# A change to a kernel

A Trainium2 kernel in Tile. Each change is traced through the code before it is run; then its result is given, and at the end why.

## The inputs

From the reference program:

~~~python
D_MODEL = 1024
BATCH = 1
SEQ = 512
DEPTH = 1
CHUNK = 64
Q_BLOCK = 128
GDN_HEADS = 4
GDN_HEAD_DIM = 128
GDN_WIDTH = GDN_HEADS * GDN_HEAD_DIM
GDN_CONV = 4
SB_HEADS = 8
SB_HEAD_DIM = 64
SB_WIDTH = SB_HEADS * SB_HEAD_DIM
SC_GROUPS = 8
SC_WIDTH = 512
SC_CONV = 3
N_BRANCH = 3
BRANCH_WIDTH = 512
D_FF = 4 * D_MODEL
EPS = 1e-6
_SIZES = (3 * GDN_WIDTH,
          GDN_WIDTH,
          GDN_HEADS,
          GDN_HEADS,
          3 * SB_WIDTH,
          SC_WIDTH,
          SC_WIDTH,
          SC_WIDTH,
          N_BRANCH * D_MODEL)
IN_PROJ_WIDTH = sum(_SIZES)
SPLIT_POINTS = tuple(int(s) for s in np.cumsum(_SIZES)[:-1])
DEPTH_2 = 2
N_A_LAYERS = max(1, DEPTH_2 // 2)
N_B_LAYERS = DEPTH_2 - N_A_LAYERS
SSM_GROUP = 16
SSM_GROUPS = D_MODEL // SSM_GROUP
SSM_STATE = 64
STEP_MIN = 1e-3
STEP_MAX = 1e-1
N_HEADS = 16
QK_NOPE_DIM = 64
QK_ROPE_DIM = 32
QK_DIM = QK_NOPE_DIM + QK_ROPE_DIM
V_DIM = 64
Q_LORA_RANK = 384
KV_LORA_RANK = 256
ROPE_THETA = 10000.0
def setup_inputs(seed=0):
    out = dict(first_inputs(seed))
    for name, value in second_inputs(seed + 1).items():
        if name != "x":
            out[name + "_2"] = value
    return out
def setup_inputs(seed=0):
    import zlib
    import numpy as np
    out = dict(_drawn_inputs(seed))
    spreads = {}
    factors = {'gdn_norm_w': 7.394,
     'norm_mix_post': 3.52,
     'norm_ffn_pre': 3.852,
     'norm_ffn_post': 4.439,
     'mix_norm_2': 8.0,
     'ffn_norm_2': 4.333,
     'ssm_lambda_re_2': 64.0,
     'ssm_lambda_im_2': 32.416,
     'ssm_log_step_2': 20.327,
     'ssm_b_re_2': 31.357,
     'ssm_b_im_2': 34.733,
     'ssm_c_re_2': 34.672,
     'ssm_c_im_2': 40.939,
     'kv_in_norm_2': 8.0,
     'mla_kv_a_norm_2': 8.0,
     'mla_k_nope_norm_2': 8.0,
     'mla_k_rope_norm_2': 8.0,
     'mla_q_a_norm_2': 8.0,
     'mla_q_nope_norm_2': 8.0,
     'mla_q_rope_norm_2': 8.0}
    for name, (base, spread) in spreads.items():
        noise = np.random.default_rng([zlib.crc32(name.encode()), seed]).standard_normal(out[name].shape)
        drawn = base * np.exp(spread * noise) if base else spread * noise
        out[name] = jnp.asarray(drawn.astype(out[name].dtype))
    for name, factor in factors.items():
        out[name] = (out[name] * factor).astype(out[name].dtype)
    return out
~~~

## The kernel

This version passes the check below. Parts that the changes do not touch are left out, as marked.

~~~python
import math
from contextlib import ExitStack, contextmanager
import numpy as np
import concourse.bass as bass
import concourse.tile as tile
from concourse import mybir
F32 = mybir.dt.float32
F32R = mybir.dt.float32r
I32 = mybir.dt.int32
ALU = mybir.AluOpType
AF = mybir.ActivationFunctionType
AX = mybir.AxisListType
P = 128
T = 512
D = 1024
KB = D // P
# ... lines 17 to 43 left out
POOL_SPLITS = ("w_gdn",)
# ... lines 45 to 61 left out
class Stream:
    RAW, SUB = 1024, 512
    def __init__(self, kern, name, plan, eng=None, first=RAW):
        self.k, self.name, self.plan, self.eng, self.first = kern, name, plan, eng, first
        self.src = kern.ins[name]
        assert sum(w for w, _ in plan) == self.src.shape[1]
# ... lines 68 to 77 left out
    def next(self):
        k = self.k
        if self.pos >= self.raw_end:
            n, _ = self.ahead(self.RAW if self.pos else self.first, self.src.shape[1])
            self.raw_base, self.raw_end = self.pos, self.pos + n
            self.raw = k.wp.tile([P, n], F32, name="wraw", tag="wraw", bufs=3, padded_shape=[P, self.RAW])
            k.nc.sync.dma_start(out=self.raw, in_=self.src[:, self.pos:self.raw_end])
        if self.pos >= self.end:
            n, blocks = self.ahead(self.SUB, self.raw_end)
            self.base, self.end = self.pos, self.pos + n
            raw = self.raw[:, self.pos - self.raw_base:self.end - self.raw_base]
            self.hi = k.wp.tile([P, n], F32R, name="whi", tag="whi", bufs=4, padded_shape=[P, self.SUB])
            self.lo = k.wp.tile([P, n], F32R, name="wlo", tag="wlo", bufs=4, padded_shape=[P, self.SUB])
            if all(g is None for _, _, g in blocks):
                k.split(self.hi, self.lo, raw, self.eng)
            else:
                for o, w, g in blocks:
                    s = slice(o, o + w)
                    if g is None:
                        k.split(self.hi[:, s], self.lo[:, s], raw[:, s], self.eng)
                    else:
                        k.split_scaled(self.hi[:, s], self.lo[:, s], raw[:, s], g)
        w = self.plan[self.i][0]
        s = slice(self.pos - self.base, self.pos - self.base + w)
        self.pos += w
        self.i += 1
        return self.hi[:, s], self.lo[:, s]
class Kern:
    def __init__(self, ctx, tc, ins, out, dbg=None):
# ... lines 107 to 110 left out
        self.cp = ctx.enter_context(tc.tile_pool(name="cp", bufs=1))
        self.wp = ctx.enter_context(tc.tile_pool(name="wp", bufs=3))
        self.dp = ctx.enter_context(tc.tile_pool(name="dp", bufs=1, space=bass.MemoryType.DRAM))
        self.sp = ctx.enter_context(tc.tile_pool(name="sp", bufs=2))
    GLOBAL = {"h": 16, "x": 8}
    @contextmanager
    def phase(self, name, banks, **slots):
        with self.tc.tile_pool(name=name, bufs=1) as pool, \
                self.tc.tile_pool(name=name + "_ps", bufs=1, space=bass.MemoryType.PSUM) as pp:
            self.pool, self.slots, self.pp, self.banks = pool, slots, pp, banks
            yield
    def slot(self, tag, dt=F32, name=None):
        if tag in self.GLOBAL:
            pool, n = self.cp, self.GLOBAL[tag]
        else:
            pool, n = self.pool, self.slots[tag]
        return pool.tile([P, T], dt, name=name or tag, tag=tag, bufs=n)
    def tmp(self, tag=None, dt=F32, shape=(P, T), bufs=2):
        if tag is None:
            return self.slot(self.ttag, dt)
        return self.sp.tile(list(shape), dt, name=tag, tag=tag, bufs=bufs)
    def ps(self, kind="d"):
        return self.pp.tile([P, T], F32, name="ps_" + kind, tag="ps_" + kind, bufs=self.banks[kind])
    def pieces(self, k, a, b):
        per = T // (a * b)
        t = [self.tmp() for _ in range(-(-k // per))]
# ... lines 137 to 148 left out
    def last_on(self, eng):
        return self.last[eng.engine]
    def pump(self, side, n=1):
        nc = self.nc
        fore = dict(self.last)
        with ExitStack() as ctx:
            for eng in (nc.vector, nc.scalar, nc.tensor, nc.gpsimd):
                if eng.engine in fore:
                    ctx.enter_context(self.tc.issue_after(fore[eng.engine]))
            for _ in range(n):
                next(side, None)
        fore[nc.gpsimd.engine] = self.last[nc.gpsimd.engine]
        self.last = fore
    def tt(self, out, a, b, op, eng=None):
        self.note((eng or self.nc.vector).tensor_tensor(out=out, in0=a, in1=b, op=op))
    def ts(self, out, a, s1, op0, s2=None, op1=None, eng=None):
        kw = {} if op1 is None else {"op1": op1}
        (eng or self.nc.vector).tensor_scalar(out=out, in0=a, scalar1=s1, scalar2=s2, op0=op0, **kw)
    def stt(self, out, a, s, b, op0, op1, eng=None):
        (eng or self.nc.vector).scalar_tensor_tensor(out=out, in0=a, scalar=s, in1=b, op0=op0, op1=op1)
    def act(self, out, a, fn=AF.Copy, **kw):
        self.note(self.nc.scalar.activation(out, a, fn, **kw))
    def split(self, hi, lo, src, eng=None):
        self.act(hi, src)
        self.tt(lo, src, hi.bitcast(F32), ALU.subtract, eng)
    def split_scaled(self, hi, lo, src, scale):
        self.act(hi, src, scale=scale)
        self.stt(lo, src, scale, hi.bitcast(F32), ALU.mult, ALU.subtract)
# ... lines 177 to 183 left out
    def pair_out(self, hi, lo, n, v, p):
# ... lines 185 to 194 left out
        for h in range(2):
            hs = slice(h * 256, h * 256 + 256)
# ... lines 197 to 207 left out
    def stream(self, name, width=P, gain=None, **kw):
        eng = self.nc.gpsimd if name in POOL_SPLITS else None
        n = self.ins[name].shape[1] // width
        return Stream(self, name, [(width, gain and gain(i)) for i in range(n)], eng, **kw)
# ... lines 212 to 220 left out
    def dense_step(self, ps, st, x, k, nk):
        for p in ps:
            wh, wl = st.next()
            self.passes(p[:wh.shape[-1]], [(wh, wl) + tuple(x)], start=(k == 0), stop=(k == nk - 1))
    def dense_into(self, ps, st, xs, start=True, stop=True):
        nk = len(xs)
        for k in range(nk):
            wh, wl = st.next()
# ... lines 229 to 231 left out
    def rsqrt(self, m, shape, tag="", out=None, k=1):
        y = self.tmp("rq_y" + tag, shape=shape)
        a = self.tmp("rq_a" + tag, shape=shape)
        yi = y.bitcast(I32)
        self.ts(yi, m.bitcast(I32), 1, ALU.logical_shift_right, -1, ALU.bitwise_xor)
# ... lines 237 to 246 left out
    def sq_acc(self, acc, src, first, eng=None):
        if first:
            self.act(acc, src, AF.Square)
        else:
            sq = self.tmp()
            self.act(sq, src, AF.Square)
            self.tt(acc, acc, sq, ALU.add, eng)
# ... lines 254 to 270 left out
    def rms_cols(self, accs, offset=None):
# ... lines 272 to 278 left out
        rs = self.cp.tile([P, 4], F32, name="rs_cols", tag="rs_cols", bufs=2)
        return self.rsqrt(m, (P, 4), out=rs, k=32)
    def keep_warm(self, n):
        if n:
            ps = self.ps("d")
            with self.tc.issue_after(self.last_on(self.nc.tensor)):
                for _ in range(n):
                    self.note(self.nc.tensor.matmul(ps[:, 0:P], lhsT=self.ones, rhs=self.ident, start=True, stop=True))
    def spread_ps(self, cols):
        ps = self.ps("s")
        for c in range(4):
            self.note(self.nc.tensor.transpose(ps[:, c * P:(c + 1) * P], cols[:, c:c + 1].to_broadcast([P, P]),
                                               self.ident))
        return ps
    def spread(self, cols):
        out = self.cp.tile([P, T], F32, name="rsb", tag="rsb", bufs=1)
        self.act(out, self.spread_ps(cols))
        return out
    def load_constants(self):
        nc = self.nc
        self.cst = self.cp.tile([P, 5 * P], F32, name="cst")
        self.cols = self.cp.tile([P, NCOLS], F32, name="cols")
        self.rows = self.cp.tile([P, NROWS], F32, name="rows")
        nc.scalar.dma_start(out=self.cols, in_=self.ins["cols"])
        self.ident = self.cst[:, 0:P]
        self.upper = self.cst[:, P:2 * P]
        self.cumneg = self.cst[:, 2 * P:3 * P]
        self.mstrict = self.cst[:, 3 * P:4 * P]
        self.minclT = self.cst[:, 4 * P:5 * P]
        self.ones = self.cp.tile([P, P], F32, name="ones")
# ... lines 309 to 314 stand in the diff
        acc = self.tmp("acc")
        for k in range(KB):
            x.append(self.slot("gp" if k < 6 else "gm", name="xin"))
            nc.scalar.dma_start(out=x[k], in_=self.ins["x"][:, k * T:(k + 1) * T])
        warm = self.ps("s")
        for _ in range(12):
            self.mm(warm[:, 0:P], self.ones, self.ones)
        st = self.gdn_stream = self.stream("w_gdn", first=512)
        ps = self.gdn_first = [self.ps("p") for _ in range(4)]
# ... lines 324 to 333 left out
    def conv_block(self, ps, scale, taps, ntap, out):
# ... lines 335 to 337 left out
        for d in range(1, ntap):
            self.stt(out[:, d:], x[:, :T - d], taps[ntap - 1 - d], out[:, d:], ALU.mult, ALU.add)
    def gdn_project(self):
        tiles = {}
        st, first = self.gdn_stream, self.gdn_first
        for part in "kqv":
            for h in range(4):
                blk = {"q": 0, "k": 4, "v": 8}[part] + h
# ... lines 346 to 349 left out
                self.act(t, c, AF.Silu)
                tiles[part, h] = t
        self.gdn = dict(tiles=tiles)
    def gdn_decay(self):
        ps = self.dense(self.stream("w_ab", 8), self.xs, M=8)
        abT = self.tmp()[:8]
        self.act(abT, ps[:8])
# ... lines 357 to 367 stand in the diff
        self.nc.vector.reciprocal(out=beta, in_=e)
        a = self.tmp("g_a", shape=H)
        self.tt(a, ab[:, :, 0:4], self.row("dt_bias").unsqueeze(1).to_broadcast(list(H)), ALU.add)
        s = self.tmp("g_s", shape=H)
# ... lines 372 to 387 stand in the diff
        self.act(t, x, AF.Abs)
        self.act(t, t, AF.Exp, scale=-1.0)
        self.act(t, t, AF.Ln, bias=1.0)
        self.stt(out, x, 0.0, t, ALU.max, ALU.add)
    def gdn_chunk_prep(self, c):
        nc, G = self.nc, self.gdn
        cs = slice(c * P, (c + 1) * P)
        H4 = [P, 4, P]
        v3 = lambda t: t.rearrange("p (h n) -> p h n", h=4)
        bc = lambda t: t[:, c, :].unsqueeze(2).to_broadcast(H4)
        def tok(part):
            ps = self.ps("p")
            for h in range(4):
                nc.tensor.transpose(ps[:, h * P:(h + 1) * P], G["tiles"][part, h][:, cs], self.ident)
# ... lines 402 to 408 left out
        for h in range(4):
            self.mm(pG[:, h * P:(h + 1) * P], G["g"][:, c, h:h + 1].to_broadcast([P, P]), self.upper)
        t1 = self.slot("gp", name="t1")
        self.tt(v3(t1), v3(pG), bc(G["G"]), ALU.subtract)
        eGb = self.slot("gp", name="eGb")
        self.act(eGb, pG, AF.Exp)
        gl = self.tmp("gl", shape=(P, 4), bufs=4)
        nc.vector.tensor_copy(out=gl, in_=v3(eGb)[:, :, P - 1])
        kdf = self.tmp("kdf", shape=(P, 4))
        self.act(kdf, v3(t1)[:, :, P - 1], AF.Exp)
        dA = self.slot("gp", name="dA")
        self.tt(v3(dA), v3(t1), self.mstrict.unsqueeze(1).to_broadcast(H4), ALU.add)
        self.act(dA, dA, AF.Exp, scale=-1.0)
        self.tt(v3(dA), v3(dA), bc(G["beta"]), ALU.mult)
        dT = self.slot("gl", name="dT")
        self.tt(v3(dT), v3(t1), self.minclT.unsqueeze(1).to_broadcast(H4), ALU.add)
# ... lines 425 to 434 left out
        rc = lambda i: y[:, 4 * i:4 * i + 4].unsqueeze(2).to_broadcast(H4)
# ... lines 436 to 440 left out
        self.tt(v3(kd), v3(kt), kdf.unsqueeze(2).to_broadcast(H4), ALU.mult, nc.gpsimd)
# ... lines 442 to 448 left out
        self.tt(v3(vb), v3(tok("v")), bc(G["beta"]), ALU.mult)
        pa, pq = self.ps("p"), self.ps("p")
        for h in range(4):
            hs = slice(h * P, (h + 1) * P)
# ... lines 453 to 457 left out
        I4 = self.ident.unsqueeze(1).to_broadcast(H4)
        I2 = self.ident.unsqueeze(1).to_broadcast([P, 2, P])
        v2 = lambda t: t.rearrange("p (h n) -> p h n", h=2)
        mk = lambda l: self.lmask[l - 1].unsqueeze(1).to_broadcast(H4)
        L = self.slot("gm", name="L")
        self.tt(v3(L), v3(A), mk(1), ALU.mult, nc.gpsimd)
        self.tt(v3(L), I4, v3(L), ALU.subtract)
        R = self.slot("gm", name="R")
        self.nc.vector.transpose(out=R, in_=L)
        for l in range(2, N_LEVELS + 1):
# ... lines 468 to 472 left out
            half = [slice(g * 2 * P, g * 2 * P + 2 * P) for g in range(2)]
            def product(a, b, g):
                ps = self.ps("p")[:, 0:2 * P]
                for h in range(2):
                    hs = slice((2 * g + h) * P, (2 * g + h + 1) * P)
                    self.mm(ps[:, h * P:h * P + P], a[:, hs], b[:, hs])
                return ps
            for g, c_ in enumerate(half):
                self.tt(v2(E[:, c_]), I2, v2(product(Al, R, g)), ALU.subtract)
# ... lines 482 to 489 left out
        return dict(kT=kT, kd=kd, qd=qd, vb=vb, aq=aq, R=R, gl=gl)
    def gdn_chunk_step(self, c, w, S):
        nc, G = self.nc, self.gdn
        H4 = [P, 4, P]
        v3 = lambda t: t.rearrange("p (h n) -> p h n", h=4)
        hs = [slice(h * P, (h + 1) * P) for h in range(4)]
        if S is not None:
# ... lines 497 to 500 left out
            self.tt(v3(X), v3(pk), G["beg"][:, c, :].unsqueeze(2).to_broadcast(H4), ALU.mult)
            self.tt(X, w["vb"], X, ALU.subtract)
# ... lines 503 to 510 left out
        if c < 3:
# ... lines 512 to 517 left out
            else:
                Sg = self.slot("gs", name="Sg")
                self.tt(v3(Sg), v3(S), w["gl"].unsqueeze(2).to_broadcast(H4), ALU.mult, nc.gpsimd)
# ... lines 521 to 533 left out
        self.tt(v3(on), v3(po), ro.unsqueeze(2).to_broadcast(H4), ALU.mult)
# ... lines 535 to 537 left out
        cs = slice(c * P, (c + 1) * P)
        for h in range(4):
            self.stt(self.ya[h][:, cs], pt[:, hs[h]], self.col("gdn_norm"), self.sgate[h][:, cs],
# ... lines 541 to 552 left out
    def gdn_core(self):
        lm = [self.slot("x", name="lmask") for _ in range(2)]
        for i in range(2):
            n = min(4, N_LEVELS - 4 * i) * P
            self.nc.scalar.dma_start(out=lm[i][:, 0:n], in_=self.ins["lmask"][:, i * T:i * T + n])
        self.lmask = [lm[i // 4][:, (i % 4) * P:(i % 4 + 1) * P] for i in range(N_LEVELS)]
        self.ya = [self.slot("y", name="ya") for _ in range(4)]
# ... lines 560 to 564 left out
    def short_conv(self):
        st = self.stream("w_sc")
        self.yc = []
        rsb2 = self.cp.tile([P, T], F32, name="rsb2", tag="rsb2", bufs=1)
# ... lines 569 to 581 left out
    def gates(self):
        st = self.stream("w_gates")
        self.gsc = [self.dp.tile([P, T], F32, name=f"gsc{i}") for i in range(24)]
        for i in range(24):
# ... lines 586 to 589 left out
            yield
    def stick_breaking(self, side):
        nc = self.nc
        cn = self.cp.tile([P, 2 * P], F32R, name="cumr")
# ... lines 594 to 613 left out
        self.yb = [(self.slot("x", F32R, name="ybh"), self.slot("x", F32R, name="ybl")) for _ in range(4)]
# ... lines 615 to 621 left out
        next(side)
        with self.tc.issue_after(pre):
            self.sb_units(stages, st, qk, V, side)
    def sb_units(self, stages, st, qk, V, side):
        n = len(stages)
        live = {}
        for i in range(n + 2):
            next(side, None)
            if i % 3 == 1:
                next(side, None)
# ... lines 632 to 638 left out
            if 2 <= i and i % 2:
                m, _, u = stages[i - 2]
                self.sb_out(m, u, V, (live.pop(i - 3), live.pop(i - 2)))
        for _ in side:
            pass
    def sb_qk(self, st):
        H = (slice(0, 64), slice(64, 128))
# ... lines 646 to 654 left out
        for h, r in enumerate(H):
            o = H[1 - h]
# ... lines 657 to 659 left out
            self.tt(q[o], t[0][r], q[r].bitcast(F32), ALU.subtract)
            for d in (r, o):
                self.act(kh[d], t[1][r])
            for d in (r, o):
                self.tt(kl[d], t[1][r], kh[r].bitcast(F32), ALU.subtract)
# ... lines 665 to 669 left out
    def sb_scores(self, par, u, qk):
        q, kh, kl = qk[par]
        tq = slice(u * 256, u * 256 + 256)
        nb = u + 1
        z = [self.ps("p") for _ in range(nb)]
        for i in range(2 * nb):
            ks = slice(i * P, (i + 1) * P)
# ... lines 677 to 730 left out
    def merge(self):
# ... lines 732 to 738 left out
        after = self.last_on(self.nc.scalar)
# ... lines 740 to 759 left out
        for k in range(KB):
            self.nc.scalar.dma_start(out=old[k], in_=self.ins["x"][:, k * T:(k + 1) * T])
# ... lines 762 to 770 left out
    def post_norm(self, wo, accs, gain, old, gain_next, keep=True, offset=None, warm=(0, 0)):
# ... lines 772 to 775 left out
        rsb = self.cp.tile([P, T], F32, name="rsb", tag="rsb", bufs=1)
# ... lines 777 to 810 left out
    def ffn_relu2(self, x, hs, gain_post, gain_next, side):
# ... lines 812 to 815 left out
        offset = self.cp.tile([P, 4], F32, name="rs2", tag="rs2", bufs=1)
        self.stt(offset, self.rms_sums, EPS / D, self.rms_sums, ALU.mult, ALU.mult)
        accs = []
        part = [self.slot("part") for _ in range(KB)]
        NQ = FF1_PARTS
        for qt in range(NQ):
            f = self.inter(32 // NQ)
            for j in range(32 // NQ):
                ps = first.pop(0) if first else self.dense(s1, hs)
                r = self.tmp()
                self.act(r, ps, AF.Relu)
# ... lines 827 to 833 stand in the diff
                    self.act(part[m], ps)
                else:
                    self.tt(part[m], ps, part[m], ALU.add)
                self.pump(side)
                if qt == NQ - 1:
                    self.sq_accs(accs, part[m], m)
        for _ in side:
            pass
        return self.post_norm(part, accs, gain_post, x, gain_next, offset=offset, warm=(10, 8))
    def ffn_swiglu(self, layer, x, gain, last=False):
# ... lines 844 to 847 left out
        for half in range(2):
# ... lines 849 to 859 left out
            for m in range(KB):
                ps = self.dense(s2, f)
                if last and half == 1:
                    o = self.tmp()
                    self.tt(o, ps, x[m], ALU.add)
                    self.nc.sync.dma_start(out=self.out[:, m * T:(m + 1) * T], in_=o)
                else:
                    self.tt(x[m], ps, x[m], ALU.add)
        return x
    def small(self, n=1):
        if self.sm_left < n:
            self.sm_tile = self.slot("sy", name="small")
            self.sm_left = 16
# ... lines 873 to 890 stand in the diff
        self.stt(r, n, -0.693359375, xc, ALU.mult, ALU.add)
        self.stt(r, n, 2.12194440e-4, r, ALU.mult, ALU.add)
        self.ts(q, r, 1.0 / math.factorial(8), ALU.mult)
        for i in range(7, 0, -1):
            self.stt(q, q, 1.0 / math.factorial(i), r, ALU.add, ALU.mult)
        self.ts(q, q, 1.0, ALU.add)
# ... lines 897 to 904 stand in the diff
    def sincos(self, sin, cos, phi, k):
        M = 12582912.0
        self.ts(k, phi, 1.0 / (2.0 * math.pi), ALU.mult, M, ALU.add)
        self.ts(k, k, M, ALU.subtract)
        for c in TWO_PI:
            self.stt(phi, k, -c, phi, ALU.mult, ALU.add)
        self.ts(phi, phi, 3.1415925, ALU.min, -3.1415925, ALU.max)
# ... lines 912 to 915 left out
    def s5_prepare(self):
        nc = self.nc
        self.sm_left = 0
        yield
        par = self.cp.tile([P, 4 * 32], F32, name="s5par")
        nc.scalar.dma_start(out=par, in_=self.ins["s5par"])
        lr, li, ls, self.s5d = (par[:, i * 32:(i + 1) * 32] for i in range(4))
        self.rho = self.cp.tile([P, 32], F32, name="rho")
        pw = self.cp.tile([P, 2 * 32], F32, name="s5pw")
# ... lines 925 to 934 stand in the diff
        phi, kk, sn, cs = ph[0][:, 0:256], ph[0][:, 256:], ph[1][:, 0:256], ph[1][:, 256:]
        self.tt(phi[:, 0:32], li, step, ALU.mult)
        for j in range(1, 8):
            self.ts(phi[:, j * 32:(j + 1) * 32], phi[:, 0:32], float(2 ** (j + 1)), ALU.mult)
        self.sincos(sn, cs, phi, kk)
        self.tt(ar, dec, cs[:, 0:32], ALU.mult)
        self.tt(ai, dec, sn[:, 0:32], ALU.mult)
        yield
        den, fr, fi, am, rd = (self.small() for _ in range(5))
        self.tt(den, lr, lr, ALU.mult)
        self.tt(t1, li, li, ALU.mult)
        self.tt(den, den, t1, ALU.add)
        nc.vector.reciprocal(out=rd, in_=den)
        self.ts(am, ar, -1.0, ALU.add)
        self.tt(fr, am, lr, ALU.mult)
        self.tt(t1, ai, li, ALU.mult)
        self.tt(fr, fr, t1, ALU.add)
        self.tt(fr, fr, rd, ALU.mult)
        self.tt(fi, ai, lr, ALU.mult)
        self.tt(t1, am, li, ALU.mult)
        self.tt(fi, fi, t1, ALU.subtract)
        self.tt(fi, fi, rd, ALU.mult)
        self.s5m = [self.dp.tile([P, 7 * T], F32, name=f"s5m{b}") for b in range(8)]
        self.s5z4 = [[self.slot("sz") for _ in range(7)]]
        for zb in self.s5z4:
# ... lines 960 to 1010 stand in the diff
            zv = z.rearrange("p (a s h k) -> p a s h k", a=4, s=4, h=2)
# ... lines 1012 to 1024 stand in the diff
            for a in range(4):
                nc.tensor.transpose(pt[:, a * P:(a + 1) * P], Z[part][:, a * P:(a + 1) * P], self.ident)
# ... lines 1027 to 1033 stand in the diff
            for part in range(2):
                self.mm(pk[:, cs_], CZ[part][:, cs_], Z[part][:, cs_], start=(part == 0), stop=(part == 1))
        lt = zb[4]
        lv = lt.rearrange("p (a n) -> p a n", a=4)
        pv = pk.rearrange("p (a n) -> p a n", a=4)
        for i in range(4):
            r = slice(32 * i, 32 * i + 32)
            self.act(lv[r, :, 0:32 * (i + 1)], pv[r, :, (3 - i) * 32:])
        yield
        pl = self.ps("p")
        for a in range(4):
            nc.tensor.transpose(pl[:, a * P:(a + 1) * P], lt[:, a * P:(a + 1) * P], self.ident)
        L = self.slot("so", name="s5L")
        for a in range(4):
            g = m * 4 + a
# ... lines 1049 to 1073 stand in the diff
        self.ones0 = self.pool.tile([P, P], F32, name="ones0", tag="ones0", bufs=1)
        self.nc.gpsimd.memset(self.ones0, 1.0)
        self.nc.gpsimd.memset(self.ones0[:, 0:1], 0.0)
        self.s5u = [self.dp.tile([P, T], F32, name=f"s5u{m}") for m in range(KB)]
        self.s5z = [self.dp.tile([P, T], F32, name=f"s5z{m}") for m in range(KB)]
        U, z = [], []
        w = {}
# ... lines 1081 to 1126 left out
    def s5_matrices(self, m, tag, js):
        mats = [self.slot(tag) for j in js]
        for t, j in zip(mats, js):
            self.nc.scalar.dma_start(out=t, in_=self.s5m[m][:, j * T:(j + 1) * T])
        return mats
    def s5_scan(self, m, U):
        nc = self.nc
        A = [slice(a * P, (a + 1) * P) for a in range(4)]
        (BR, BI), (ER, EI) = self.s5_matrices(m, "matB", (1, 2)), self.s5_matrices(m, "matE", (5, 6))
        pr, pi = self.ps("p"), self.ps("p")
        for a in A:
            self.mm(pr[:, a], BR[:, a], U[:, a])
        for a in A:
            self.mm(pi[:, a], BI[:, a], U[:, a])
        br, bi, t1, t2 = (self.slot("sa", name=n) for n in ("s5br", "s5bi", "s5t1", "s5t2"))
        self.tt(br, pr, ER, ALU.mult)
        self.tt(t1, pi, EI, ALU.mult)
        self.tt(br, br, t1, ALU.add, nc.gpsimd)
        self.tt(bi, pi, ER, ALU.mult)
        self.tt(t2, pr, EI, ALU.mult)
        self.tt(bi, bi, t2, ALU.subtract, nc.gpsimd)
# ... lines 1148 to 1151 left out
        for o, i_ in ((sr, br), (si, bi)):
            nc.vector.tensor_tensor_scan(out=o, data0=rho, data1=i_, initial=0.0, op0=ALU.mult, op1=ALU.add)
        return ER, EI, sr, si
    def s5_states(self, ER, EI, sr, si):
        nc = self.nc
        v4 = lambda t: t.rearrange("p (a c) -> p a c", a=4)
        Xr, Xi, t1, t2 = (self.slot("sx", name=n) for n in ("s5Xr", "s5Xi", "s5t1", "s5t2"))
# ... lines 1159 to 1164 left out
        self.tt(f(t1), f(EI), f(si), ALU.mult)
        self.tt(g(Xr), g(Xr), f(t1), ALU.subtract, nc.gpsimd)
        self.tt(g(Xi), f(ER), f(si), ALU.mult)
        self.tt(f(t2), f(EI), f(sr), ALU.mult)
        self.tt(g(Xi), g(Xi), f(t2), ALU.add, nc.gpsimd)
        return Xr, Xi
    def s5_out(self, m, U, Xr, Xi):
        nc = self.nc
        v4 = lambda t: t.rearrange("p (a c) -> p a c", a=4)
        A = [slice(a * P, (a + 1) * P) for a in range(4)]
        L, CR, CI = self.s5_matrices(m, "matC", (0, 3, 4))
        py = self.ps("s")
# ... lines 1177 to 1188 left out
    def rope_tables(self):
        nc = self.nc
        sh = [P, 4, 16]
        posi = self.tmp("m_posi", dt=I32, shape=(P, 4))
# ... lines 1193 to 1196 left out
        self.tt(w[0], pos.unsqueeze(2).to_broadcast(sh), self.row("inv_freq").unsqueeze(1).to_broadcast(sh), ALU.mult)
        self.sincos(w[1], w[2], w[0], w[3])
        tabs = {}
        for nm in ("q", "k"):
            g = self.row(nm + "_rope")
            t = self.cp.tile([P, 4, 4, 16], F32, name="rope_" + nm)
            for i, (src, half) in enumerate(((w[2], 0), (w[1], 1), (w[1], 0), (w[2], 1))):
                gb = g[:, half * 16:half * 16 + 16].unsqueeze(1).to_broadcast(sh)
# ... lines 1205 to 1207 left out
    def rope(self, out, x, tab, sh):
        n = math.prod(sh[1:])
        t = [self.tmp() for _ in range(-(-n // 128))]
        names = "abcd"[:len(sh) - 1]
        dims = {c: s for c, s in zip(names, sh[1:])}
        per = T // n
        t = [t[i // per][:, i % per * n:(i % per + 1) * n].rearrange(
            f"p ({' '.join(names)}) -> p {' '.join(names)}", **dims) for i in range(4)]
# ... lines 1216 to 1220 left out
        self.tt(out[..., 0:16], t[0], t[1], ALU.subtract)
# ... lines 1222 to 1232 left out
    def latent_scale(self, accs, sizes, name):
# ... lines 1234 to 1242 left out
        out = self.cp.tile([P, 2, n, 4], F32, name="ls_" + name)
        yv = y.rearrange("p (i c) -> p i c", i=n)
        self.tt(out[:, 0], yv, self.rs.unsqueeze(1).to_broadcast([P, n, 4]), ALU.mult)
        self.tt(out[:, 1], out[:, 0], out[:, 0], ALU.mult)
        return [(out[:, 0, i], out[:, 1, i]) for i in range(n)]
    def mla(self, x):
        nc = self.nc
        tabs = self.rope_tables()
        wide = self.cp.tile([P, T], F32, name="rsb2", tag="rsb2", bufs=1)
# ... lines 1252 to 1254 left out
        st = Stream(self, "w_mla_a", [(w, self.col("kv_in", k)) for k in range(KB) for w in widths]
                    + [(P, self.col("mix1", k)) for _ in range(3) for k in range(KB)])
        first = self.dense_group(st, hs, "ddp")
        self.rs = self.rms_cols([self.pre_acc])
        self.rs2 = self.cp.tile([P, 4], F32, name="rs2", tag="rs2", bufs=1)
# ... lines 1260 to 1272 left out
        self.tt(krt, pt[:, 0:P].rearrange("p (c n) -> p c n", c=4), r[1][0].unsqueeze(2).to_broadcast(s3), ALU.mult)
        krope = self.cp.tile(s3, F32, name="krope")
        self.rope(krope, krt, lambda i: tabs["k"][:, i], [P, 4, 16])
        sa = st
        plans = dict(k=[(256, None)] * 2, q=[(384, None)] * 3, o=[(P, None)] * 16)
        plans["v"] = plans["k"]
        st = Stream(self, "w_heads", [b for part in HEADS_ORDER for b in plans[part[0]]], nc.gpsimd)
        heads = [{} for _ in range(4)]
        copy_k = lambda x: nc.gpsimd.tensor_copy(out=x, in_=krope.unsqueeze(2).to_broadcast([P, 4, 4, 32]))
        tab_q = lambda i: tabs["q"][:, i].unsqueeze(2).to_broadcast([P, 4, 4, 16])
        make = dict(k=lambda t: self.mla_tokens(t, st, lat["kv"], 64, copy_k),
# ... lines 1284 to 1286 left out
        def more(n):
            for part in (next(order) for _ in range(n)):
                g = int(part[1])
                if part[0] == "o":
                    yield from self.mla_wo(outs[g], st, x)
                else:
                    t = heads[g][part[0]] = []
                    yield from make[part[0]](t)
                    yield
        for _ in more(MLA_EARLY):
            pass
        lat["q"] = self.mla_latent([self.dense(sa, hs, kind="z") for _ in range(3)], "q_a")
        lat["q"] = (lat["q"][0], self.latent_scale((lat["q"][1],), (3 * P,), "q")[0])
        for _ in more(MLA_FIRST - MLA_EARLY):
# ... lines 1301 to 1304 left out
        for n in range(32 + MLA_AHEAD):
            if n < 32:
                g, l, u = units[n]
                if n % 8 == 0:
                    parts = (6 - MLA_FIRST, 4, 4, 1)[g]
                    total = sum(MLA_PIECES[p[0]] for p in HEADS_ORDER[done:done + parts])
                    done, side, taken = done + parts, more(parts), 0
# ... lines 1312 to 1322 left out
            if n < 24 or n >= 24 + MLA_AHEAD:
                for _ in range(round(total * MLA_PACE[n % 8]) - taken):
                    next(side, None)
                taken = max(taken, round(total * MLA_PACE[n % 8]))
        for _ in more(1):
            pass
        return x
    def mla_wo(self, os_, st, x):
        for m in range(KB):
            ps = self.dense(st, os_)
            self.tt(x[m], ps, x[m], ALU.add)
            yield
    def token_major(self, st, lat, width):
        w = [st.next() for _ in lat]
        per = T // width
        for c in range(4):
            if c % per == 0:
                ps = self.ps("d")
            cs = slice(c * P, (c + 1) * P)
            o = ps[:, c % per * width:(c % per + 1) * width]
            self.passes(o, [(lat[i][0][:, cs], lat[i][1][:, cs]) + w[i] for i in range(len(lat))])
            yield c, o
    def mla_tokens(self, head, st, latent, nq, rot):
        nc = self.nc
        cl, (r, r2) = latent
        tok = self.pool.tile([P, 4, 4, 96], F32, name="tok", tag="tok", bufs=4)
        parts = [(0, 64)] if nq == 64 else [(0, 64), (64, 96)]
        n = len(parts)
        sh = [P, n, 4, 4]
        ssq = self.tmp(f"m_ssq{n}", shape=sh)
        for c, ps in self.token_major(st, cl, 4 * nq):
# ... lines 1354 to 1359 left out
            yield
        m = self.tmp(f"hs_m{n}", shape=sh)
        for i, (lo, hi) in enumerate(parts):
            self.stt(m[:, i], ssq[:, i], 1.0 / (hi - lo), r2.unsqueeze(2).to_broadcast([P, 4, 4]), ALU.mult, ALU.mult)
        self.ts(m, m, EPS, ALU.add)
        y = self.rsqrt(m.rearrange("p i c h -> p (i c h)"), (P, 16 * n), f"h{n}")
        s = self.tmp(f"hs_s{n}", shape=sh)
        yv = y.rearrange("p (i c h) -> p i c h", i=n, c=4)
        for i in range(n):
            self.tt(s[:, i], yv[:, i], r.unsqueeze(2).to_broadcast([P, 4, 4]), ALU.mult)
        yield
        scaled = lambda i, w: s[:, i].unsqueeze(3).to_broadcast([P, 4, 4, w])
# ... lines 1372 to 1375 left out
        yield
# ... lines 1377 to 1379 left out
    def mla_values(self, head, st, latent):
        cl, (r, r2) = latent
        for c, ps in self.token_major(st, cl, 256):
            head.append(self.slot("v", F32R, name="v"))
            self.value_split(head[c], ps, r[:, c:c + 1])
            yield
    def mla_qk(self, l, q, k):
        qk = []
        for src, gcol in ((q, "qk_q"), (k, "qk_k")):
# ... lines 1389 to 1394 left out
            self.stt(lo, pt[:96], gc, hi.bitcast(F32), ALU.mult, ALU.subtract)
# ... lines 1396 to 1400 left out
    def mla_probs(self, u, qk, wide):
        nc = self.nc
        (qh, ql), (kh, kl) = qk
        sc = 1.0 / math.sqrt(96)
        nb = u + 1
        z = [self.ps("z") for _ in range(nb)]
        p = [self.slot("mp") for _ in range(nb)]
        mx = self.tmp("a_mx", shape=(P, 2), bufs=4)
        sm = self.tmp("a_sm", shape=(P, 2), bufs=4)
        cols = []
        for a, (b, c0) in enumerate(self.mla_place(u)):
# ... lines 1412 to 1414 left out
            ts_ = slice(i * P, (i + 1) * P)
            self.passes(z[b][:, c0:c0 + N], [(qh[:, ts_], ql[:, ts_], kh[:, 0:N], kl[:, 0:N])])
            cs = slice(c0, c0 + n)
            cols.append((b, cs))
            if a == 0:
                nc.gpsimd.memset(p[b][:, c0 + n:c0 + n + P], 0.0)
            nc.vector.tensor_tensor_reduce(out=p[b][:, cs], in0=z[b][:, cs], in1=wide[:, 4 * P - n:], scale=1.0,
                                           scalar=-3e38, op0=ALU.add, op1=ALU.max, accum_out=mx[:, a:a + 1])
        self.ts(mx, mx, -sc, ALU.mult)
        for a, (b, cs) in enumerate(cols):
            self.act(p[b][:, cs], p[b][:, cs], AF.Exp, scale=sc, bias=mx[:, a:a + 1], accum_out=sm[:, a:a + 1])
        nc.vector.reciprocal(out=sm, in_=sm)
        for a, (b, cs) in enumerate(cols):
            self.ts(p[b][:, cs], p[b][:, cs], sm[:, a:a + 1], ALU.mult, eng=nc.gpsimd if a else None)
        return p
    def mla_turn(self, u, p):
        place = self.mla_place(u)
        hl = []
        for b in range(u + 1):
            pt = self.ps("p")
            for j in (2 * b, 2 * b + 1):
                for a, (bi, c0) in enumerate(place):
                    oo = j % 2 * 256 + a * P
                    self.nc.tensor.transpose(pt[:, oo:oo + P], p[bi][:, c0 + j * P:c0 + (j + 1) * P], self.ident)
# ... lines 1439 to 1447 left out
    def dump_blocks(self, name, tiles):
        if name in self.dbg:
            for h, tl in enumerate(tiles):
# ... lines 1451 to 1454 left out
                self.nc.sync.dma_start(out=self.dbg[name][:, h * T:(h + 1) * T], in_=tl)
    def build(self):
        self.load_constants()
        with self.phase("mix", dict(d=3, p=4, s=1), qkv=12, gl=12, gp=6, gm=6, gs=5, y=8, t=4, tg=1):
# ... lines 1459 to 1468 left out
            self.mark("sb")
            self.stick_breaking(self.gates())
            self.dump_blocks("ya", self.ya)
            self.dump_blocks("yb", self.yb)
            self.dump_blocks("yc", self.yc)
            self.mark("merge")
            wo, accs, old = self.merge()
# ... lines 1476 to 1482 stand in the diff
        with self.phase("s5", dict(d=4, p=3, s=1), ut=4, U=5, matB=4, matE=6, matC=6, sa=6, sb=4, sx=7, rf=2, zz=6, t=4):
            self.mark("s5")
            x = self.s5_layer(x, hs)
            self.dump_blocks("x3", x)
        with self.phase("ffn2", dict(d=6, s=2), f=22, t=8):
            self.mark("ffn2")
            x = self.ffn_swiglu(0, x, "ffn0")
            self.dump_blocks("x4", x)
        with self.phase("mla", dict(d=2, z=2, p=3, s=1), c=10, v=8, os=4, mp=7, pt=8, tm=3, t=3):
# ... lines 1492 to 1497 stand in the diff
def lay(w):
    k, m = w.shape
    return w.reshape(k // P, P, m // P, P).transpose(1, 2, 0, 3)
def first_group(w, n):
    return np.concatenate([w[:, :n].transpose(0, 2, 1, 3).reshape(P, -1), w[:, n:].reshape(P, -1)], 1)
def host_arrays(inp):
    f = np.float32
# ... lines 1505 to 1507 left out
    A["x"] = x.T.reshape(KB, P, T).transpose(1, 0, 2).reshape(P, KB * T)
# ... lines 1509 to 1534 left out
    pairs = lambda t: t.reshape(32, 2, 64, -1).transpose(1, 2, 0, 3).reshape(P, -1)
    ls = np.repeat(sq["ssm_log_step_2"][0][:, None], 64, 1)
    d = sq["ssm_d_2"][0].reshape(32, 32)
    A["s5par"] = np.concatenate([pairs(sq["ssm_lambda_re_2"][0]), pairs(sq["ssm_lambda_im_2"][0]), pairs(ls),
                                 np.tile(d.T, (4, 1))], 1)
    A["s5b"] = np.concatenate([pairs(sq["ssm_b_re_2"][0]), pairs(sq["ssm_b_im_2"][0])], 1)
    tr = lambda t: pairs(t.transpose(0, 2, 1))
# ... lines 1542 to 1551 left out
    parts = dict(k=kvb[:, 0], v=kvb[:, 1], q=qb, o=wo)
    parts = [parts[part[0]][int(part[1])] for part in HEADS_ORDER]
    A["w_heads"] = np.concatenate(parts, 1)
    A["pos"] = sq["positions_2"][0].reshape(4, P).T
# ... lines 1556 to 1560 left out
    vec = lambda v: v.reshape(-1, P).T
# ... lines 1562 to 1568 left out
    put("ffn1", vec(sq["ffn_norm_2"][1]))
# ... lines 1570 to 1590 left out
def kernel(**inputs):
# ... lines 1592 to 1597 left out
    out = nc.dram_tensor("out", (P, KB * T), F32, kind="ExternalOutput").ap()
# ... lines 1599 to 1601 left out
    got = r.results[0]["out"].reshape(P, KB, T)
    return np.ascontiguousarray(got.transpose(2, 1, 0).reshape(1, T, D))
~~~

## The check

Each version is built for the chip and then run in the instruction-level simulator with its race detector on. The run must end, and the outputs must be finite and agree with the reference within bounds. A version can fail by a data race, a semaphore race, a deadlock, NaN or inf, wrong values, a read of memory that it has not written, or a refusal by the build. The simulator fills memory that was never written with NaN and refuses most reads of bytes that still belong to an earlier tile. Tile gives a tile its slot at its first write; tiles of one tag take their slots in the order in which the code first writes them, while other ready work may be reordered; a deadlock over slots is found when the kernel is built.

## Change 1, to the kernel above

~~~diff
--- before.py
+++ after.py
@@ -309,6 +309,16 @@
         nc.vector.memset(self.ones, 1.0)
         warm = self.cp.tile([P, 1], F32, name="warm")
         self.act(warm, self.ones[:, 0:1])
+        self.pad(self.cp, 112)
+        self.slot("h")
+        for _ in range(2):
+            self.cp.tile([P, 4], F32, name="rs_cols", tag="rs_cols", bufs=2)
+        self.gdn_small = {n: self.cp.tile([P, 4, w], F32, name=n) for n, w in
+                          (("ab", 8), ("beta", 4), ("gdecay", 4), ("gcum", 4), ("beg", 4))}
+        self.pad(self.cp, 16)
+    def pad(self, pool, n):
+        self.pads = getattr(self, "pads", 0) + 1
+        pool.tile([P, n], F32, name=f"pad{self.pads}", bufs=1)
     def first_norm(self):
         nc = self.nc
         self.xs, x = [], []
@@ -357,11 +367,11 @@
         pt = self.ps("s")
         for c in range(4):
             self.nc.tensor.transpose(pt[:, c * 8:(c + 1) * 8], abT[:, c * P:(c + 1) * P], self.ident[:8, :8])
-        ab = self.cp.tile([P, 4, 8], F32, name="ab")
+        ab = self.gdn_small["ab"]
         self.tt(ab, pt[:, 0:32].rearrange("p (c h) -> p c h", c=4),
                 self.rs.unsqueeze(2).to_broadcast([P, 4, 8]), ALU.mult)
         H = (P, 4, 4)
-        beta = self.cp.tile(list(H), F32, name="beta")
+        beta = self.gdn_small["beta"]
         e = self.tmp("g_e", shape=H)
         self.act(e, ab[:, :, 4:8], AF.Exp, scale=-1.0)
         self.ts(e, e, 1.0, ALU.add)
@@ -372,16 +382,16 @@
         self.softplus(s, a, self.tmp("g_t", shape=H))
         ea = self.tmp("g_ea", shape=(P, 4))
         self.act(ea, self.row("a_log"), AF.Exp)
-        g = self.cp.tile(list(H), F32, name="gdecay")
+        g = self.gdn_small["gdecay"]
         self.tt(g, s, ea.unsqueeze(1).to_broadcast(list(H)), ALU.mult)
         self.ts(g, g, -1.0, ALU.mult)
         pg = self.ps("s")
         self.mm(pg[:, 0:16], self.upper, g.rearrange("p c h -> p (c h)"))
-        G = self.cp.tile(list(H), F32, name="gcum")
+        G = self.gdn_small["gcum"]
         self.act(G.rearrange("p c h -> p (c h)"), pg[:, 0:16])
         eG = self.tmp("eG", shape=H)
         self.act(eG, G, AF.Exp)
-        beg = self.cp.tile(list(H), F32, name="beg")
+        beg = self.gdn_small["beg"]
         self.tt(beg, beta, eG, ALU.mult)
         self.gdn.update(beta=beta, g=g, G=G, beg=beg)
     def softplus(self, out, x, t):
@@ -827,7 +837,7 @@
                 self.stt(r, ps, 0.0, r, ALU.max, ALU.mult)
                 self.split(f[j][0], f[j][1], r)
                 if qt or j > 2:
-                    self.pump(side, 2 if j % 4 == 3 else 1)
+                    self.pump(side)
             for m in range(KB):
                 ps = self.dense(s2, f)
                 if qt == 0:
@@ -873,18 +883,14 @@
         o = (16 - self.sm_left) * 32
         self.sm_left -= n
         return self.sm_tile[:, o:o + 32 * n]
-    def cmul(self, out_r, out_i, ar, ai, br, bi, t1, t2, eng=None, conj=False):
-        eng = eng or self.nc.vector
-        self.tt(out_r, ar, br, ALU.mult, eng)
-        self.tt(t1, ai, bi, ALU.mult, eng)
-        self.tt(out_r, out_r, t1, ALU.add if conj else ALU.subtract, eng)
-        self.tt(out_i, ar, bi, ALU.mult, eng)
-        self.tt(t2, ai, br, ALU.mult, eng)
-        self.tt(out_i, out_i, t2, ALU.subtract if conj else ALU.add, eng)
-    def exp_exact(self, out, x):
-        n, r, q, e = (self.small() for _ in range(4))
+    def cmul2(self, out, a, fr, fi, t1, t2):
+        self.tt(t1, a, fr, ALU.mult)
+        self.tt(t2, a, fi, ALU.mult)
+        self.tt(out[:, 0], t1[:, 0], t2[:, 1], ALU.subtract)
+        self.tt(out[:, 1], t1[:, 1], t2[:, 0], ALU.add)
+    def exp_exact(self, out, x, scratch):
+        n, r, q, e, xc, *two = scratch
         M = 12582912.0
-        xc = self.small()
         self.ts(xc, x, 100.0, ALU.min, -115.0, ALU.max)
         self.ts(n, xc, 1.0 / math.log(2.0), ALU.mult, M, ALU.add)
         self.ts(n, n, M, ALU.subtract)
@@ -897,8 +903,8 @@
         self.ts(e, n, 0.5, ALU.mult, M, ALU.add)
         self.ts(e, e, M, ALU.subtract)
         self.tt(n, n, e, ALU.subtract)
-        for h in (e, n):
-            i = self.small().bitcast(I32)
+        for h, t in zip((e, n), two):
+            i = t.bitcast(I32)
             self.ts(i, h, 127.0, ALU.add, 8388608.0, ALU.mult)
             self.tt(q, q, i.bitcast(F32), ALU.mult)
         self.nc.vector.tensor_copy(out=out, in_=q)
@@ -925,10 +931,11 @@
         ph = [self.slot("sy", name="s5ph") for _ in range(2)]
         ar, ai = pw[:, 0:32], pw[:, 32:64]
         step, dec, t1, t2 = (self.small() for _ in range(4))
-        self.exp_exact(step, ls)
+        scratch = [self.small() for _ in range(7)]
+        self.exp_exact(step, ls, scratch)
         yield
         self.tt(t1, lr, step, ALU.mult)
-        self.exp_exact(dec, t1)
+        self.exp_exact(dec, t1, scratch)
         self.tt(t1, dec, dec, ALU.mult)
         self.tt(self.rho, t1, t1, ALU.mult)
         yield
@@ -960,51 +967,65 @@
             for z in zb:
                 nc.gpsimd.memset(z, 0.0)
         yield
+        eb = self.pool.tile([P, 2 * T], F32, name="s5eb", tag="s5eb", bufs=1)
+        self.s5eb = eb.rearrange("p (x a c) -> p x a c", x=2, a=32)
+        nc.gpsimd.memset(self.s5eb[:, 0, :, 0:1], 1.0)
+        nc.gpsimd.memset(self.s5eb[:, 1, :, 0:1], 0.0)
+        for k in range(4):
+            self.s5_double(self.s5eb, k, slice(0, 32), sn, cs)
+            if k:
+                yield
         for hf in range(2):
             yield from self.s5_half(hf, fr, fi, ar, ai, sn, cs)
+    def s5_scratch(self, *dims):
+        n = 2 * math.prod(dims)
+        names = "abc"[:len(dims)]
+        return [self.slot("sy", name="s5t")[:, 0:n].rearrange(
+            f"p (x {' '.join(names)}) -> p x {' '.join(names)}", x=2, **dict(zip(names, dims))) for _ in range(2)]
+    def s5_double(self, e, k, pairs, sn, cs):
+        n, w = 1 << k, pairs.stop - pairs.start
+        o = (k + 1) * 32 + pairs.start
+        fac = [q[:, o:o + w].unsqueeze(1).unsqueeze(3).to_broadcast([P, 2, w, n]) for q in (cs, sn)]
+        self.cmul2(e[:, :, :, n:2 * n], e[:, :, :, 0:n], *fac, *self.s5_scratch(w, n))
     def s5_half(self, hf, fr, fi, ar, ai, sn, cs):
         nc = self.nc
         NP, K = 16, 16
         ps_ = slice(hf * NP, (hf + 1) * NP)
         W = NP * K
-        sh = [P, NP, K]
-        v = lambda t: t.rearrange("p (a k) -> p a k", k=K)
-        b3 = lambda t: t[:, ps_].unsqueeze(2).to_broadcast(sh)
-        tb, tc_ = ([v(t[:, 0:W]), v(t[:, W:2 * W])] for t in (self.slot("sy", name="s5t") for _ in range(2)))
+        v = lambda t: t.rearrange("p (x a k) -> p x a k", x=2, k=K)
+        b3 = lambda t: t[:, ps_].unsqueeze(1).unsqueeze(3).to_broadcast([P, 2, NP, K])
         raw = [self.slot("sy", name="s5raw") for _ in range(2)]
         for r, nm in zip(raw, ("s5b", "s5c")):
             for q in range(2):
                 nc.scalar.dma_start(out=r[:, q * W:(q + 1) * W],
                                     in_=self.ins[nm][:, q * 512 + hf * W:q * 512 + (hf + 1) * W])
-        br, bi = v(raw[0][:, 0:W]), v(raw[0][:, W:])
-        cr, ci = v(raw[1][:, 0:W]), v(raw[1][:, W:])
-        big = lambda: self.pool.tile([P, 4 * W], F32, name="s5pw", tag="s5pw", bufs=4)
-        Br, Bi, Cr, Ci = big(), big(), big(), big()
-        pw = lambda t, n: v(t[:, n * W:(n + 1) * W])
+        B, C = (self.pool.tile([P, 8 * W], F32, name="s5pw", tag="s5pw", bufs=2) for _ in range(2))
+        pw = lambda t, n: v(t[:, 2 * n * W:2 * (n + 1) * W])
         yield
-        self.cmul(pw(Br, 3), pw(Bi, 3), b3(fr), b3(fi), br, bi, *tb)
+        self.cmul2(pw(B, 3), v(raw[0]), b3(fr), b3(fi), *self.s5_scratch(NP, K))
         yield
         for n in (2, 1, 0):
-            self.cmul(pw(Br, n), pw(Bi, n), b3(ar), b3(ai), pw(Br, n + 1), pw(Bi, n + 1), *tb)
+            self.cmul2(pw(B, n), pw(B, n + 1), b3(ar), b3(ai), *self.s5_scratch(NP, K))
             yield
         def c_powers():
-            prev = cr, ci
+            prev = v(raw[1])
             for n in range(4):
-                self.cmul(pw(Cr, n), pw(Ci, n), b3(ar), b3(ai), prev[0], prev[1], *tc_, nc.gpsimd)
-                prev = pw(Cr, n), pw(Ci, n)
+                self.cmul2(pw(C, n), prev, b3(ar), b3(ai), *self.s5_scratch(NP, K))
+                prev = pw(C, n)
                 yield
         c_pw = c_powers()
         for b in range(4):
-            for _ in self.s5_block(hf * 4 + b, b, Br, Bi, Cr, Ci, cr, ci, sn, cs):
+            if b == 0:
+                next(c_pw)
+            for _ in self.s5_block(hf * 4 + b, b, B, C, v(raw[1]), sn, cs):
                 if b == 0:
                     next(c_pw, None)
                 yield
-    def s5_block(self, m, b, Br, Bi, Cr, Ci, cr, ci, sn, cs):
+    def s5_block(self, m, b, B, C, c0, sn, cs):
         nc = self.nc
-        W = 256
         pr = slice(b * 4, b * 4 + 4)
         dst = self.s5m[m]
-        pw4 = lambda t: t.rearrange("p (s a k) -> p a s k", s=4, k=16)[:, pr]
+        pw4 = lambda t, part: t.rearrange("p (s x a k) -> p x a s k", s=4, x=2, k=16)[:, part, pr]
         rep = lambda t: t[:, pr].unsqueeze(2).to_broadcast([P, 4, 4, 16])
         zb = self.s5z4[0]
         def expand(z, src, neg):
@@ -1012,13 +1033,17 @@
             for h in range(2):
                 r = slice(64 * h, 64 * h + 64)
                 self.act(zv[r, :, :, h, :], src[r], scale=-1.0 if neg else 1.0)
-        Z = zb[0:2]
+        Z, CZ = zb[0:2], zb[2:4]
         for part in range(2):
-            expand(Z[part], pw4((Br, Bi)[part]), False)
+            expand(Z[part], pw4(B, part), False)
+        et = self.pool.tile([P, 2 * T], F32, name="s5e", tag="s5e", bufs=1)
+        e = et.rearrange("p (x a c) -> p x a c", x=2, a=4)
+        nc.vector.tensor_copy(out=e[:, :, :, 0:16], in_=self.s5eb[:, :, m * 4:m * 4 + 4])
+        self.s5_double(e, 4, slice(m * 4, m * 4 + 4), sn, cs)
         yield
-        CZ = zb[2:4]
         for part in range(2):
-            expand(CZ[part], rep((cr, ci)[part]), part == 1)
+            expand(CZ[part], rep(c0[:, part]), part == 1)
+        self.s5_double(e, 5, slice(m * 4, m * 4 + 4), sn, cs)
         yield
         for part in range(2):
             pt = self.ps("p")
@@ -1027,7 +1052,6 @@
             o = self.slot("so", name="s5o")
             self.act(o, pt)
             nc.sync.dma_start(out=dst[:, (1 + part) * T:(2 + part) * T], in_=o)
-        yield
         pk = self.ps("p")
         for a in range(4):
             cs_ = slice(a * P, (a + 1) * P)
@@ -1049,25 +1073,13 @@
             self.stt(L[:, a * P:(a + 1) * P], self.ident, self.s5d[:, g:g + 1], pl[:, a * P:(a + 1) * P],
                      ALU.mult, ALU.add)
         nc.sync.dma_start(out=dst[:, 0:T], in_=L)
-        yield
         for part in range(2):
             z = zb[5 + part]
-            expand(z, pw4((Cr, Ci)[part]), part == 1)
+            expand(z, pw4(C, part), part == 1)
             nc.sync.dma_start(out=dst[:, (3 + part) * T:(4 + part) * T], in_=z)
-        e = [self.slot("so", name="s5e") for _ in range(2)]
-        ev = [t.rearrange("p (a c) -> p a c", a=4) for t in e]
-        nc.gpsimd.memset(ev[0][:, :, 0:1], 1.0)
-        nc.gpsimd.memset(ev[1][:, :, 0:1], 0.0)
-        tt_ = self.slot("so", name="s5et")
-        tv = tt_.rearrange("p (a c) -> p a c", a=4)
-        for k in range(7):
-            n = 1 << k
-            o = (k + 1) * 32 + m * 4
-            fac = [q[:, o:o + 4].unsqueeze(2).to_broadcast([P, 4, n]) for q in (cs, sn)]
-            self.cmul(ev[0][:, :, n:2 * n], ev[1][:, :, n:2 * n], ev[0][:, :, 0:n], ev[1][:, :, 0:n],
-                      fac[0], fac[1], tv[:, :, 0:n], tv[:, :, n:2 * n])
-        for part in range(2):
-            nc.sync.dma_start(out=dst[:, (5 + part) * T:(6 + part) * T], in_=e[part])
+        yield
+        self.s5_double(e, 6, slice(m * 4, m * 4 + 4), sn, cs)
+        nc.sync.dma_start(out=dst[:, 5 * T:7 * T], in_=et)
         yield
     def s5_layer(self, x, hs):
         st = self.stream("w_s5in")
@@ -1476,7 +1488,7 @@
             self.mark("post0")
             x, hs = self.post_norm(wo, accs, "norm_mix_post", old, "norm_ffn_pre", keep=False, warm=(10, 8))
             self.dump_blocks("x1", x)
-        with self.phase("ffn1", dict(d=4, p=2, s=2), f=16, part=8, t=3, sy=8, sz=7, so=3):
+        with self.phase("ffn1", dict(d=4, p=2, s=2), f=16, part=8, t=3, sy=7, sz=7, so=2):
             self.mark("ffn1")
             x, hs = self.ffn_relu2(x, hs, "norm_ffn_post", "mix0", self.s5_prepare())
             self.dump_blocks("x2", x)
@@ -1492,6 +1504,7 @@
             self.mark("mla")
             x = self.mla(x)
             self.dump_blocks("x5", x)
+            self.pad(self.sp, 16)
         with self.phase("ffn3", dict(d=6, s=2), f=22, t=8):
             self.mark("ffn3")
             self.ffn_swiglu(1, x, "ffn1", last=True)
~~~

### Trace

**Step 1. The hunks in order.**
- `load_constants`: two `cp` pads (112 and 16 floats), an unused `h` tile, two unused `rs_cols` tiles, and five tiles in `gdn_small`.
- `gdn_decay`: takes ab, beta, gdecay, gcum and beg from that dict.
- `ffn_relu2`: one pump per j.
- `cmul` becomes `cmul2` on a real/imaginary axis; `exp_exact` takes a scratch list.
- `s5_prepare`: 7 shared smalls, tile `s5eb`, and four doublings.
- `s5_half`: scratch pairs per call, B and C as [P, 8W], C powers on VectorE.
- `s5_block`: a tile `s5e`, doublings k=4..6, two yields removed, one added before the last doubling, one DMA for the tables.
- `phase("ffn1")`: sy 8 to 7, so 3 to 2. A 16-float pad in `sp` after mla.

**Step 2. Unwritten tiles.** Can the extra `h`, `rs_cols` and pad tiles hold slots for ever? A slot is given at the first write, and none of these is ever written, so none occupies one. The 16 `h` and 2 `rs_cols` slots stay for their later users.

Do the five names in the comprehension share one tag with one buffer? Shapes are [P,4,8] and [P,4,4], as before. Each is written in `gdn_decay` before being read: `self.tt(ab, ...)`, `reciprocal(out=beta, ...)`, `self.tt(g, ...)`, `self.act(G..., pg)`, `self.tt(beg, ...)`.

**Step 3. Smalls.** step, dec, t1, t2 make 4; scratch makes 11; den, fr, fi, am, rd make 16. `sm_left` starts at 0, so one tile of 16×32 = 512 columns serves exactly. `n, r, q, e, xc, *two` leaves two tiles for `zip((e, n), two)`. In the second call x is t1, which is not in scratch. Reuse adds only WAW and WAR edges, which Tile tracks.

**Step 4. cmul2 arithmetic.** t1 = (ar·fr, ai·fr), t2 = (ar·fi, ai·fi). Output 0 is ar·fr − ai·fi; output 1 is ai·fr + ar·fi. This is the old product. All outputs are disjoint from `a`: `pw(B, n)` against `pw(B, n+1)`, and n:2n against 0:n.

Are the operands legal? They have a partition dim and three free dims, [P,2,w,n], with factors broadcast by zero steps. `tab_q` in the kernel's rope uses a [P,4,4,16] broadcast of the same rank. All operands lie in SBUF and start at partition 0, so the quadrant hazard in the Trainium skill's page on VectorE does not arise.

**Step 5. Doublings.** `s5eb` is 1024 floats, x=2, a=32, so c=16. Column 0 is memset to 1 and 0.
- k=0: n=1, o=32, factor angle 4φ; it writes column 1.
- k=3: n=8, o=128; it writes 8:16. Scratch is 2·32·8 = 512 columns, which just fits T.
- In the block, c=128. The copy fills 0:16 from pairs m·4..m·4+3, at most 28..31.
- k=4 has n=16, o=160+4m; k=6 has n=64, o=224+4m, ending at 256 for m=7, the width of cs. Scratch is 2·4·64 = 512.

Factor block j holds 2^(j+1)φ, and the doubling at k needs 4·2^k·φ, which is block k+1. That agrees with the removed loop. Columns 0:16, 16:32, 32:64 and 64:128 are all written before the DMA. `et` is laid out (x a c), so 5T:6T gets the real part and 6T:7T the imaginary part, as `s5_scan` reads them.

**Step 6. B and C layout.** raw holds q·W with W=256, so `v(raw)` gives x=2, a=16, k=16. `pw(t, n)` takes 512n:512(n+1) of 2048. `pw4` splits (s x a k) with s=4, x=2, a=16; indexing part and pr gives [P,4,4,16] as (a s k), which `expand` needs. `rep(c0[:, part])` gives [P,4,4,16] too.

**Step 7. Are all C powers written before block 0 reads them?** The old code had one more yield ahead of that read after L and one after the transposes. Now `next(c_pw)` runs before block 0 (power 0). The yield after Z and the first doubling gives power 1, after CZ power 2, after `lt` power 3. Then `expand(z, pw4(C, part), ...)` runs. All four are present, with none to spare. Blocks 1 to 3 find C complete.

**Step 8. Slots of sy = 7.** Lasting tiles are ph[1] (sn, cs) and the smalls tile. ph[0] ends after `sincos`. In half 0 raw[0] and raw[1] are live too, which makes 4 and leaves 3. Each `cmul2` needs two and releases both at its end, so it always proceeds. raw[0] ends after B[3], raw[1] after block 3's CZ expand. Half 1's raws are written after that in code order, and find slots free. A wait never points to a later tile.

so = 2: two `s5o` and one `s5L` per block; each is released by its own DMA. s5e with one buffer: the next block's copy waits for this block's DMA, which waits only on k=6. s5pw with two buffers: half 1's B and C follow the last reads of half 0. PSUM "p" keeps its pt, pt, pk, pl order on two banks.

**Step 9. Pump.** Fewer pumps leave no work undone: `for _ in side: pass` drains whatever is left before `post_norm`. `self.last[nc.gpsimd.engine]` is still read although C powers left GpSimd; the `kd` product in the mix phase has already noted that engine. Issue-after edges go from earlier foreground instructions to later side ones, and in this phase foreground and side share no tile tag, so the foreground waits for no side tile and no cycle forms.

**Step 10. Dead names.** W, sh, tb, tc_, cr and ci have no use left in the printed part of these functions. Whether an omitted line calls `cmul` cannot be seen.

**Step 11. Space.** ffn1 had 45 slots of 2 KiB plus 16 KiB of s5pw = 106 KiB. It now has 43·2 + 16 + 4 + 4 = 110 KiB. mla takes 43·2 + 4·6 (tok, 6144 bytes each) = 110 KiB, so ffn1 reaches a level that a passing phase already uses, beside the same outer pools. The rest of the growth is 448 + 64 + 64 = 576 bytes of pads. The outer pools' total depends on omitted sizes, so it cannot be formed.

**Step 12. Weighing.** No printed line leads to a fault. The riskiest new access is block 0's read of C power 3, closed by `if b == 0: next(c_pw)` with the three yields ahead of it. What remains is the space total and omitted callers. The forecast is a pass.

Verdict before the run: it passes the check (chance of passing: 82 in 100).

### Result

The version passed the check. It also gave the right result on a Trainium2 chip.

## Why change 1 passed

A near version read memory that it had not written, or went out of bounds:

~~~text
RuntimeError: Attempt to read data for sbuf tensor s5pw_6747 (id: 1255) accessed memory that's potentially conflicting with
  - sg_5525 (line 127, 
~~~

From that version to this one:

~~~diff
--- before.py
+++ after.py
@@ -884,12 +884,4 @@
         self.sm_left -= n
         return self.sm_tile[:, o:o + 32 * n]
-    def cmul(self, out_r, out_i, ar, ai, br, bi, t1, t2, eng=None, conj=False):
-        eng = eng or self.nc.vector
-        self.tt(out_r, ar, br, ALU.mult, eng)
-        self.tt(t1, ai, bi, ALU.mult, eng)
-        self.tt(out_r, out_r, t1, ALU.add if conj else ALU.subtract, eng)
-        self.tt(out_i, ar, bi, ALU.mult, eng)
-        self.tt(t2, ai, br, ALU.mult, eng)
-        self.tt(out_i, out_i, t2, ALU.subtract if conj else ALU.add, eng)
     def cmul2(self, out, a, fr, fi, t1, t2):
         self.tt(t1, a, fr, ALU.mult)
@@ -1024,4 +1016,6 @@
         c_pw = c_powers()
         for b in range(4):
+            if b == 0:
+                next(c_pw)
             for _ in self.s5_block(hf * 4 + b, b, B, C, v(raw[1]), sn, cs):
                 if b == 0:
~~~

The change could most easily have broken in `s5_half`. Block 0 reads all four C powers through `expand(z, pw4(C, part), part == 1)`, while `c_powers` writes one power for each `next`.

`s5_block` now yields three times before that read: after the k=4 doubling, after the k=5 doubling, and after the `lt` copies. The removed code yielded five times, with two more after the `s5o` stores and after the store of `L`. Three `next(c_pw, None)` calls write powers 0 to 2. The added `if b == 0:` / `next(c_pw)` writes power 0 before the block starts, so the yields give powers 1 to 3, exactly four.

The near version lacks those two lines, so power 3, columns 1536 to 2047 of C, is read in block 0 before any instruction writes it. Its message reports a read of an `s5pw` tile on bytes that conflict with the earlier tile `sg_5525`. The printed part names no instruction, but all four B powers are written before the block loop, and the added `next(c_pw)` is the only difference that changes what is emitted, so the tile is C and the bytes are those of power 3. The other difference, the deleted `cmul`, emits no instructions by itself.

The deciding rule comes from the message and the check: for most reads, a tile's bytes must be written before they are read.

The trace in hindsight. Step 7 decided it: it counted the C powers against the yields and named the added `next(c_pw)`, and the near run confirms that there is none to spare.

Step 5 is false in one phrase, "Factor block j holds 2^(j+1)φ": block 0 holds φ, since `phi[:, 0:32]` is `li` times `step`. The doublings use only blocks 1 to 7, so its result stands.

Step 10 is false for `W` as worded: `s5_half` still sets `W = NP * K` and uses it in the `raw` loads, the `s5pw` shape and `pw`. Only the `W = 256` of `s5_block` is gone, and nothing there uses it, so no fault follows.

The other recounted numbers hold: 16 smalls, scratch of 512 columns, 110 KiB for both phases, and 576 bytes of pads.

The pass settles the space total of step 11 and the omitted callers of step 10. Steps 9 to 11 rested partly on left-out lines.

To carry over. When yields are removed from a generator whose caller advances a second generator at each yield, count the advances before the first read of what the second one writes, and compare that count with the pieces read.
